# A change to a kernel

A Trainium2 kernel in Tile. Each change is traced through the code before it is run; then its result is given, and at the end why.

## The inputs

From the reference program:

~~~python
D_MODEL = 2048
BATCH = 1
SEQ = 512
DEPTH = 1
D_MIX = D_MODEL
D_SGU = D_MIX // 2
D_NA = D_MIX - D_SGU
SGU_CHUNK = 128
SGU_GROUP = 128
SGU_GROUPS = D_SGU // SGU_GROUP
NA_HEAD_DIM = 64
NA_HEADS = D_NA // NA_HEAD_DIM
GRID_W = 64
NA_KH_MAX = 8
NA_KW = 16
NA_QC = 16
NA_KC = NA_QC + NA_KW
IN_SPLITS = (D_SGU, 2 * D_SGU, 3 * D_SGU, 3 * D_SGU + D_NA, 3 * D_SGU + 2 * D_NA, 3 * D_SGU + 3 * D_NA)
D_IN = 3 * D_SGU + 4 * D_NA
DEEPNORM_ALPHA = (2 * DEPTH) ** 0.25
DEEPNORM_BETA = (8 * DEPTH) ** -0.25
ADA_SCALE = 0.1
LN_EPS = 1e-5
kernel_name = "hybrid_sgu_natten_deepnorm_adaln"
_first_inputs = setup_inputs
_narrow_inputs = setup_inputs
_drawn_inputs = setup_inputs
def setup_inputs(seed: int = 0) -> dict:
    key = jax.random.key(seed)
    ks = jax.random.split(key, 14)
    f32 = jnp.float32
    n = lambda k, s: jax.random.normal(k, s, f32)
    return {
        "x": n(ks[0], (BATCH, SEQ, D_MODEL)),
        "c": n(ks[1], (BATCH, D_MODEL)),
        "w_ada": n(ks[2], (DEPTH, D_MODEL, 3 * D_MODEL)) * (D_MODEL ** -0.5) * ADA_SCALE,
        "b_ada": n(ks[3], (DEPTH, 3 * D_MODEL)) * 0.01,
        "w_in": n(ks[4], (DEPTH, D_MODEL, D_IN)) * (D_MODEL ** -0.5),
        "sgu_norm_g": 1.0 + 0.02 * n(ks[5], (DEPTH, D_SGU)),
        "sgu_norm_b": 0.02 * n(ks[6], (DEPTH, D_SGU)),
        "w_spatial": n(ks[7], (DEPTH, SGU_GROUPS, SGU_CHUNK, SGU_CHUNK)) * (SGU_CHUNK ** -0.5),
        "b_spatial": 1.0 + 0.02 * n(ks[8], (DEPTH, SGU_GROUPS, SGU_CHUNK)),
        "rpb": 0.1 * n(ks[9], (DEPTH, NA_HEADS, 2 * NA_KH_MAX - 1, 2 * NA_KW - 1)),
        "w_out": n(ks[10], (DEPTH, D_MIX, D_MODEL)) * (D_MIX ** -0.5) * DEEPNORM_BETA,
        "ln_g": 1.0 + 0.02 * n(ks[11], (DEPTH, D_MODEL)),
        "ln_b": 0.02 * n(ks[12], (DEPTH, D_MODEL)),
    }
def setup_inputs(seed=0):
    import zlib
    import numpy as np
    out = dict(_first_inputs(seed))
    spreads = {}
    factors = {'b_ada': 8.0,
     'sgu_norm_g': 8.0,
     'sgu_norm_b': 8.0,
     'b_spatial': 8.0,
     'rpb': 8.0,
     'ln_g': 2.905,
     'ln_b': 2.906}
    for name, (base, spread) in spreads.items():
        noise = np.random.default_rng([zlib.crc32(name.encode()), seed]).standard_normal(out[name].shape)
        drawn = base * np.exp(spread * noise) if base else spread * noise
        out[name] = __import__('jax').numpy.asarray(drawn.astype(out[name].dtype))
    for name, factor in factors.items():
        out[name] = (out[name] * factor).astype(out[name].dtype)
    return out
def setup_inputs(seed=0):
    out = dict(_narrow_inputs(seed))
    wider = {'sgu_norm_g': 5.23,
     'sgu_norm_b': 5.03,
     'b_spatial': 5.85,
     'rpb': 4.42,
     'ln_g': 3.27,
     'ln_b': 3.27}
    for name, times in wider.items():
        mean = out[name].mean()
        out[name] = (mean + times * (out[name] - mean)).astype(out[name].dtype)
    return out
def setup_inputs(seed=0):
    import zlib
    import numpy as np
    out = dict(_drawn_inputs(seed))
    spreads = {}
    factors = {}
    for name, (base, spread) in spreads.items():
        noise = np.random.default_rng([zlib.crc32(name.encode()), seed]).standard_normal(out[name].shape)
        drawn = base * np.exp(spread * noise) if base else spread * noise
        out[name] = __import__('jax').numpy.asarray(drawn.astype(out[name].dtype))
    for name, factor in factors.items():
        out[name] = (out[name] * factor).astype(out[name].dtype)
    return out
~~~

## The kernel

This version passes the check below.

~~~python
from contextlib import ExitStack
from itertools import chain
import concourse.bass as bass
import concourse.tile as tile
from concourse import mybir
from concourse.masks import make_identity
from concourse._compat import with_exitstack
F32 = mybir.dt.float32
F32R = mybir.dt.float32r
AF = mybir.ActivationFunctionType
ALU = mybir.AluOpType
AX = mybir.AxisListType
PSUM = bass.MemoryType.PSUM
P = 128
D = 2048
T = 512
NK = D // P
NT = T // P
ALPHA = 2.0 ** 0.25
EPS = 1e-5
DH = 64
RPB_LEN = 512
COL_U, COL_V, COL_ZA = 0, 1024, 2048
COL_Q, COL_K, COL_VB, COL_ZB = 3072, 4096, 5120, 6144
RAW = 4
RAWG = 2
ADA = 7
SETS = 3
V, U, ZA, VZ0, KQ0 = range(5)
SEGMENTS = [([0], [VZ0, V, U, ZA, KQ0]), ([1], [VZ0, V, U, ZA, KQ0]), ([2], [VZ0, V, U, ZA, KQ0]), ([3], [VZ0, V, U, ZA, KQ0]),
            ([4, 5], [VZ0, V, U, ZA, KQ0]), ([6, 7], [KQ0, U, V, VZ0, ZA])]
BEFORE_LAST = 5 * 6
FIRST_GATE = 56
AHEAD, PER_PAIR = 16, 16
LASTS = [1, 1, 0, 0, 0, 0, 1, 1]
PACE_FIRST = (1.7, 24)
PACES = [(1.05, 1), (1.2, 3.15), (1.2, 3.3), (1.2, 3.15)]
PACE_GATE = (1.6, 2)
PIECES = [768, 512, 512, 256]
QUERIES = [(0, 192), (64, 320), (192, 448), (320, 512)]
SLOTS = [0, 192, 448, 704, 896]
def run(main, side, pace=1, start=0, finish=True):
    for i, _ in enumerate(main):
        if i >= start:
            for _ in range(int((i - start + 1) / pace) - int((i - start) / pace)):
                next(side, None)
    for _ in side if finish else ():
        pass
@with_exitstack
def hybrid_kernel(ctx: ExitStack, tc: tile.TileContext, x, c, w_ada, b_ada_cols, b_gate, w_in,
                  sgu_g, sgu_b, w_sp, b_sp, rpb, band_mask, w_out, ln_g, ln_b, out):
    nc = tc.nc
    pin = tc.keep_in_program_order
    const = ctx.enter_context(tc.tile_pool(name="const", bufs=1))
    wst = ctx.enter_context(tc.tile_pool(name="wst", bufs=3))
    ps_m = ctx.enter_context(tc.tile_pool(name="ps_m", bufs=4, space=PSUM))
    ps_x = ExitStack()
    ps_a = ps_x.enter_context(tc.tile_pool(name="ps_a", bufs=1, space=PSUM))
    rings = {"x": [ps_x.enter_context(tc.tile_pool(name="ps_x", bufs=2, space=PSUM))], "m": [ps_m]}
    turn = [0]
    def bank(ring="x"):
        turn[0] += ring == "m"
        pool = rings[ring][turn[0] % 5 == 0 if len(rings[ring]) > 1 else 0]
        return pool.tile([P, T], F32, name="ps" + ring, tag=ring)
    x_v = x.rearrange("(n p) d -> n p d", p=P)
    out_v = out.rearrange("(n p) d -> n p d", p=P)
    w_in_v = w_in.rearrange("(k p) n -> p k n", p=P)
    w_out_v = w_out.rearrange("(k p) n -> p k n", p=P)
    w_ada_v = w_ada.rearrange("(k p) n -> p k n", p=P)
    c_sb = const.tile([P, NK], F32, name="c_sb")
    nc.sync.dma_start(out=c_sb, in_=c)
    bada = const.tile([P, 2, NK], F32, name="bada")
    nc.scalar.dma_start(out=bada, in_=b_ada_cols.rearrange("p (s k) -> p s k", s=2))
    nc.vector.tensor_scalar(out=bada[:, 1, :], in0=bada[:, 1, :], scalar1=1.0, scalar2=None, op0=ALU.add)
    ones = const.tile([P, P], F32R, name="ones")
    nc.vector.memset(ones.bitcast(F32), 1.0)
    one = ones.bitcast(F32)[:, 0:1]
    gb = const.tile([P, 2, 8], F32, name="gb")
    nc.scalar.dma_start(out=gb[:, 0, :], in_=sgu_g)
    nc.scalar.dma_start(out=gb[:, 1, :], in_=sgu_b)
    mask = const.tile([P, 160], F32, name="mask")
    nc.scalar.dma_start(out=mask, in_=band_mask)
    nc.scalar.activation(out=c_sb, in_=c_sb, func=AF.Silu)
    ident = const.tile([P, P], F32, name="ident")
    make_identity(nc, ident)
    mhalf = const.tile([P, 16], F32, name="mhalf")
    nc.vector.memset(mhalf, -0.5)
    h_hi = const.tile([P, NK, T], F32R, name="h_hi")
    h_lo = const.tile([P, NK, T], F32R, name="h_lo")
    gate1 = const.tile([P, D], F32, name="gate1")
    def tok(t):
        return slice(t * P, (t + 1) * P)
    def rsqrt_var(var, n, rstd):
        t = wst.tile([P, n], F32, name="vareps", tag="vareps", bufs=2)
        nc.vector.tensor_scalar(out=t, in0=var, scalar1=EPS, scalar2=None, op0=ALU.add)
        nc.gpsimd.tensor_tensor(out=rstd, in0=t, in1=mhalf[:, :n], op=ALU.pow)
    plan = []
    loaded = []
    ready = []
    at = [0, 0]
    ada_before, ada_tiles, ada_load = [], [], [None]
    hold = [None]
    depth = [SETS]
    def plan_group(src, pieces, ks, lo):
        for k0 in ks:
            plan.append((src, k0, pieces, lo))
    def gate_part(step):
        return step // 2, slice((step % 2) * 1024, (step % 2 + 1) * 1024)
    def pump():
        while True:
            gate = at[0] < len(plan) and isinstance(plan[at[0]], int)
            room = (RAWG if gate else RAW - 1) - sum(g == gate for g, _ in loaded)
            w_room = at[0] < len(plan) and room > 0
            a_room = bool(ada_before) and len(ada_tiles) < ADA
            if a_room and (ada_before[0] <= at[0] or not w_room):
                ada_load[0](ada_tiles)
                ada_before.pop(0)
            elif w_room and (not ada_before or ada_before[0] > at[0]):
                load_w()
            else:
                return
    def load_w():
        what = plan[at[0]]
        at[0] += 1
        if isinstance(what, int):
            j, cs = gate_part(what)
            raw = hold[0].tile([P, 1024], F32, name="rawg", tag="rawg", bufs=RAWG)
            nc.sync.dma_start(out=raw, in_=w_ada_v[:, j, 2 * D + cs.start:2 * D + cs.stop])
        else:
            src, k0, pieces, _ = what
            raw = wst.tile([P, 1024], F32, name="raw", tag="raw", bufs=RAW)
            o = 0
            for c0, w in pieces:
                nc.sync.dma_start(out=raw[:, o:o + 2 * w].rearrange("p (k w) -> p k w", k=2), in_=src[:, k0:k0 + 2, c0:c0 + w])
                o += 2 * w
        loaded.append((isinstance(what, int), raw))
    def split_w():
        pump()
        if not loaded:
            load_w()
        what = plan[at[1]]
        at[1] += 1
        raw = loaded.pop(0)[1]
        if isinstance(what, int):
            j, cs = gate_part(what)
            pin(nc.vector.scalar_tensor_tensor(out=gate1[:, cs], in0=raw, scalar=c_sb[:, j:j + 1], in1=gate1[:, cs],
                                               op0=ALU.mult, op1=ALU.add))
            return
        src, k0, pieces, lo = what
        shape = [P, 1024]
        if src is w_out_v and pieces[0][0] >= T:
            c0, w = pieces[0]
            half = raw.rearrange("p (k w) -> p k w", k=2)
            nc.vector.tensor_tensor(out=half, in0=half, in1=gate1[:, c0:c0 + w].rearrange("p (o w) -> p o w", o=1).to_broadcast([P, 2, w]), op=ALU.mult)
        if len(plan) - 6 < at[1] <= len(plan) - 2:
            hi = hold[0].tile(shape, F32R, name="khi", tag="khi", bufs=4)
            low = hold[0].tile(shape, F32R, name="klo", tag="klo", bufs=4)
        else:
            if at[1] <= BEFORE_LAST and at[1] % (SETS + 1) == 0:
                hi, low = [hold[0].tile(shape, F32R, name=n, tag="extra", bufs=2) for n in ("xhi", "xlo")]
            else:
                hi = wst.tile(shape, F32R, name="whi", tag="whi", bufs=SETS)
                low = wst.tile(shape, F32R, name="wlo", tag="wlo", bufs=SETS)
        nc.scalar.copy(out=hi, in_=raw)
        eng = nc.gpsimd if lo == "pool" else nc.vector
        eng.tensor_tensor(out=low, in0=raw, in1=hi.bitcast(F32), op=ALU.subtract)
        ready.append((hi, low, k0, [w for _, w in pieces]))
    def split_halves():
        chunks = []
        for n in range(4):
            if n < 2:
                pump()
                _, k0, pieces, _ = plan[at[1]]
                at[1] += 1
                raw = loaded.pop(0)[1]
                hi, low = [wst.tile([P, 1024], F32R, name=name, tag=name, bufs=SETS) for name in ("whi", "wlo")]
                chunks.append((raw, hi, low, k0, [w for _, w in pieces]))
            raw, hi, low, k0, widths = chunks[n % 2]
            raw_k, hi_k, low_k = [t.rearrange("p (c k w) -> p k c w", k=2, w=widths[0])[:, n // 2] for t in (raw, hi, low)]
            pin(nc.scalar.copy(out=hi_k, in_=raw_k))
            pin(nc.gpsimd.tensor_tensor(out=low_k, in0=raw_k, in1=hi_k.bitcast(F32), op=ALU.subtract))
            if n >= 2:
                ready.append((hi, low, k0, widths))
            yield
    def next_ws(n):
        while at[1] < len(plan) and len(ready) < depth[0] + (at[1] < BEFORE_LAST):
            split_w()
        return [ready.pop(0) for _ in range(n)]
    def next_w():
        return next_ws(1)[0]
    def mm3(ps, wl, i, kl, chan_major, first, last, part=slice(0, T), of=lambda i: slice(i, T, 4)):
        hi, lo, k0, widths = wl
        kk = k0 + kl
        col, o = i * P if chan_major else part.start, 0
        for w in widths:
            if col < w:
                break
            col, o = col - w, o + 2 * w
        cs = slice(o + kl * w + col, o + kl * w + (col + P if chan_major else part.stop))
        if chan_major:
            trip = ((hi[:, cs], h_hi[:, kk, :]), (hi[:, cs], h_lo[:, kk, :]), (lo[:, cs], h_hi[:, kk, :]))
        else:
            t_hi, t_lo = h_hi[:, kk, of(i)], h_lo[:, kk, of(i)]
            trip = ((t_hi, hi[:, cs]), (t_hi, lo[:, cs]), (t_lo, hi[:, cs]))
        for j, (a, b) in enumerate(trip):
            nc.tensor.matmul(ps, lhsT=a, rhs=b, start=first and j == 0, stop=last and j == 2)
    def mm_vz(ps, wl, i, kl, first, last):
        if i >= 2:
            mm3(ps, wl, i, kl, True, first, last)
            return
        hi, lo, k0, (w, _) = wl
        cs = slice(kl * w, (kl + 1) * w)
        for t in range(2):
            a_hi, a_lo = [h[:, k0 + kl, tok(2 * i + t)] for h in (h_hi, h_lo)]
            for j, (a, b) in enumerate(((a_hi, hi), (a_hi, lo), (a_lo, hi))):
                nc.tensor.matmul(ps[:, t * w:(t + 1) * w], lhsT=a, rhs=b[:, cs], start=first and t == 0 and j == 0,
                                 stop=last and t == 1 and j == 2)
    def project(kind, evac):
        pss = [bank("m") for _ in range(4)]
        for ch in range(8):
            wl = next_w()
            for i in range(4):
                for kl in range(2):
                    ends = ch + kl == 0, ch == 7 and kl == 1
                    if kind == "vz":
                        mm_vz(pss[i], wl, i, kl, *ends)
                    else:
                        mm3(pss[i], wl, i, kl, kind == "c", *ends)
                if ch == 7:
                    evac(i, pss[i])
                yield
    KQS = [[(COL_K + q * 256, 256), (COL_Q + q * 256, 256)] for q in range(4)]
    VZS = [[(COL_VB + q * 256, 256), (COL_ZB + q * 256, 256)] for q in range(4)]
    EVEN = list(range(0, NK, 2))
    firsts = {V: [(COL_V, 512)], U: [(COL_U, 512)], ZA: [(COL_ZA, 512)], VZ0: VZS[0], KQ0: KQS[0]}
    for pairs, order in SEGMENTS:
        for q in order:
            plan_group(w_in_v, firsts[q], [2 * pair for pair in pairs], "pool")
    for q in range(1, 4):
        for pieces in (VZS[q], KQS[q]):
            for k in EVEN:
                plan_group(w_in_v, pieces, [k], "pool" if k == 12 else "dve")
    for col in (COL_V, COL_U, COL_ZA):
        plan_group(w_in_v, [(col + 512, 512)], EVEN, "dve")
    for step in range(32):
        plan.insert(FIRST_GATE + (step // 2) * 5 + 3 * (step % 2), step)
    for cg in range(4):
        plan_group(w_out_v, [(cg * 512, 512)], [8, 10, 12, 14, 0, 2, 4, 6], "dve")
    ya = ctx.enter_context(tc.tile_pool(name="ya", bufs=1))
    y_a0 = ya.tile([P, 4, T], F32, name="y_a0")
    y_a0 = [y_a0[:, i, :] for i in range(4)]
    res = []
    def vz_products(wl, last, evac=None):
        for i in range(4):
            for kl in range(2):
                mm_vz(res[i], wl, i, kl, False, last and kl == 1)
            if last:
                evac(i, res[i])
            yield
    mid = ExitStack()
    spool = mid.enter_context(tc.tile_pool(name="spool", bufs=1))
    def room(i, dtype=F32):
        return spool.tile([P, 1024], dtype, name="s", tag=f"s{i}")
    def four(*rooms):
        return [t[:, i * T:(i + 1) * T] for t in map(room, rooms) for i in range(2)]
    acc_v = four(0, 1)
    acc_z = four(2, 3)
    yb = mid.enter_context(tc.tile_pool(name="yb", bufs=1))
    y_b = [[t[:, i, :] for i in range(4)] for t in [yb.tile([P, 4, T], F32, name=f"y_b{i}") for i in range(2)]]
    accs = {V: (acc_v, False), U: (y_a0, True), ZA: (acc_z, True), KQ0: (y_b[1], True)}
    scratch = [gate1[:, i * T:(i + 1) * T] for i in range(4)]
    with tc.tile_pool(name="ph1", bufs=1) as ph1:
        hold[0] = ph1
        ada_groups = [(0, 1), (1, 1)] + [(k, 2) for k in EVEN[1:]]
        ada_plan = [(k0, nk, j0, 4 // nk) for k0, nk in ada_groups for j0 in range(0, NK, 4 // nk)]
        ada_at = [0]
        def load_ada(tiles):
            k0, nk, j0, step = ada_plan[ada_at[0]]
            ada_at[0] += 1
            w = nk * P
            wt = ph1.tile([P, step, 2, w], F32, name="wada", tag="ada", bufs=ADA)
            for s in range(2):
                nc.sync.dma_start(out=wt[:, :, s, :],
                                  in_=w_ada_v[:, j0:j0 + step, s * D + k0 * P:s * D + k0 * P + w])
            tiles.append(wt)
        ada_load[0] = load_ada
        for k0, nk in ada_groups:
            ada_before += [2 if k0 == 1 else 5 * k0 // 2 - 2 * (k0 > 2)] * (4 * nk)
        def ada_next():
            if not ada_tiles:
                pump()
            return ada_tiles.pop(0)
        modc = ph1.tile([P, 2, NK], F32, name="modc")
        zeros = h_lo[:, NK - 1, :P]
        nc.vector.memset(zeros.bitcast(F32), 0.0)
        xt = ph1.tile([P, NT, D], F32, name="xt")
        acc_ps = [ps_a.tile([P, T], F32, name=f"ada{i}") for i in range(2)]
        def ada_both(kk, rows):
            acc = acc_ps[0][:, :2 * P].rearrange("p (s w) -> p s w", s=2)
            even = scratch[0][:, :2 * P].rearrange("p (s w) -> p s w", s=2)
            pc = acc_ps[1][:, T - 2:]
            for j0 in range(0, NK, 4):
                wt = ada_next()
                for j in range(j0, j0 + 4):
                    cj = c_sb[:, j:j + 1]
                    if j % 4 in rows:
                        for s in range(2):
                            pin(nc.tensor.matmul(pc[:, s:s + 1], lhsT=wt[:, j - j0, s, :], rhs=cj, start=j == rows[0] and s == 0,
                                                 stop=False, skip_group_check=True))
                    elif j == 0:
                        nc.vector.tensor_scalar(out=acc, in0=wt[:, j - j0], scalar1=cj, scalar2=None, op0=ALU.mult)
                    else:
                        nc.vector.scalar_tensor_tensor(out=even if j == NK - 2 else acc, in0=wt[:, j - j0], scalar=cj, in1=acc,
                                                       op0=ALU.mult, op1=ALU.add)
                pump()
                yield
            for s in range(2):
                pin(nc.tensor.matmul(pc[:, s:s + 1], lhsT=even[:, s, :], rhs=one, start=False, stop=s == 1, skip_group_check=True))
            nc.vector.tensor_tensor(out=modc[:, :, kk:kk + 1], in0=pc.rearrange("p (s k) -> p s k", s=2), in1=bada[:, :, kk:kk + 1], op=ALU.add)
            yield
        def ada_vector(k0, nk, before=()):
            w, step = nk * P, 4 // nk
            even, both = [t[:, :2 * w].rearrange("p (s w) -> p s w", s=2) for t in scratch[:2]]
            accs = [t[:, :2 * w].rearrange("p (s w) -> p s w", s=2) for t in acc_ps]
            for j0 in range(0, NK, step):
                wt = ada_next()
                for j in range(j0, j0 + step):
                    cj, acc = c_sb[:, j:j + 1], accs[j % 2]
                    if j < 2:
                        nc.vector.tensor_scalar(out=acc, in0=wt[:, j - j0], scalar1=cj, scalar2=None, op0=ALU.mult)
                    else:
                        nc.vector.scalar_tensor_tensor(out=even if j == NK - 2 else acc, in0=wt[:, j - j0], scalar=cj, in1=acc,
                                                       op0=ALU.mult, op1=ALU.add)
                pump()
                yield
                if j0 == 2 * (k0 > 4):
                    yield from before
            nc.vector.tensor_tensor(out=both, in0=accs[1], in1=even, op=ALU.add)
        def ada_end(k0, nk):
            pc = acc_ps[0][:, T - 2:] if nk == 1 else bank()[:, :4]
            pc = pc.rearrange("p (s k) -> p s k", s=2)
            for s in range(2):
                for i in range(nk):
                    nc.tensor.matmul(pc[:, s, i:i + 1], lhsT=scratch[1][:, (nk * s + i) * P:(nk * s + i + 1) * P], rhs=one, start=True, stop=True)
            nc.vector.tensor_tensor(out=modc[:, :, k0:k0 + nk], in0=pc, in1=bada[:, :, k0:k0 + nk], op=ALU.add)
            yield
            for kk in range(k0, k0 + nk):
                make_h(kk, nk == 1)
                yield
        def make_h(kk, direct=False):
            xn = xt[:, :, kk * P:(kk + 1) * P]
            h_hi_k, h_lo_k = [h[:, kk, :].rearrange("p (n k) -> p n k", n=NT) for h in (h_hi, h_lo)]
            sc, bi = modc[:, 1, kk:kk + 1], modc[:, 0, kk:kk + 1]
            if direct:
                nc.scalar.activation(out=h_hi_k, in_=xn, func=AF.Identity, scale=sc, bias=bi)
                xn, x_k = scratch[2].rearrange("p (n k) -> p n k", n=NT), xn
                pin(nc.vector.tensor_scalar(out=xn, in0=x_k, scalar1=sc, scalar2=bi, op0=ALU.mult, op1=ALU.add))
            else:
                nc.scalar.activation(out=xn, in_=xn, func=AF.Identity, scale=sc, bias=bi)
                nc.scalar.copy(out=h_hi_k, in_=xn)
            nc.vector.tensor_tensor(out=h_lo_k, in0=xn, in1=h_hi_k.bitcast(F32), op=ALU.subtract)
        def prepare():
            for kk, rows in ((0, (1, 3)), (1, (3,))):
                yield from ada_both(kk, rows)
                make_h(kk, True)
                yield
            before = iter(())
            for k0 in EVEN[1:]:
                yield from ada_vector(k0, 2, before)
                yield
                before = ada_end(k0, 2)
            yield from before
        prep = prepare()
        def advance(n):
            for _ in range(n):
                next(prep, None)
        mv = ph1.tile([P, NT, 2], F32, name="mv")
        rstd = ph1.tile([P, NT], F32, name="rstd")
        for n in range(NT):
            for i in range(0, D, 1024):
                nc.sync.dma_start(out=xt[:, n, i:i + 1024], in_=x_v[n][:, i:i + 1024])
        def statistics(n):
            st = ph1.tile([P, 4, 6], F32, name="st", tag="st", bufs=2)
            for i in range(4):
                nc.vector.bn_stats(out=st[:, i, :], in_=xt[:, n, i * T:(i + 1) * T])
            nc.vector.bn_aggr(out=mv[:, n, :], in_=st)
            nc.vector.tensor_scalar(out=mv[:, n, 0:1], in0=mv[:, n, 0:1], scalar1=-1.0, scalar2=None, op0=ALU.mult)
            nc.vector.tensor_scalar(out=mv[:, n, 1:2], in0=mv[:, n, 1:2], scalar1=EPS, scalar2=None, op0=ALU.add)
        def inverse(n):
            nc.gpsimd.tensor_tensor(out=rstd[:, n:n + 1], in0=mv[:, n, 1:2], in1=mhalf[:, 0:1], op=ALU.pow)
        def normalise(n):
            xn = xt[:, n, :]
            for q in range(4):
                cs = slice(q * T, (q + 1) * T)
                eng = nc.vector if n >= 2 and q % 2 == 0 else nc.gpsimd
                pin(eng.tensor_scalar(out=xn[:, cs], in0=xn[:, cs], scalar1=mv[:, n, 0:1], scalar2=rstd[:, n:n + 1],
                                      op0=ALU.add, op1=ALU.mult))
                pt = bank("m").rearrange("p (i k) -> p i k", i=4)
                for i in range(4):
                    nc.tensor.transpose(pt[:, i, :], xn[:, q * T + i * P:q * T + (i + 1) * P], ident)
                nc.scalar.copy(out=xn[:, cs].rearrange("p (i k) -> p i k", i=4), in_=pt)
                yield
        for n in range(NT):
            statistics(n)
            if n:
                for _ in normalise(n - 1):
                    pass
            inverse(n)
        lasts = normalise(NT - 1)
        for what in LASTS:
            next(prep if what else lasts, None)
        halves = split_halves()
        for what in (0, 1, 0, 1, 0, 0):
            next(prep if what else halves)
        res += [bank("m") for _ in range(4)]
        turn[0] = 4
        def sum_evac(q, i, ps, seg):
            acc = accs[q][0][i]
            if seg == 0:
                nc.scalar.copy(out=acc, in_=ps)
            elif q == ZA and seg < 4:
                part = scratch[2 + i % 2]
                nc.scalar.copy(out=part, in_=ps)
                nc.gpsimd.tensor_tensor(out=acc, in0=part, in1=acc, op=ALU.add)
            else:
                nc.vector.tensor_tensor(out=acc, in0=ps, in1=acc, op=ALU.add)
        def sums(q, wls, i, seg):
            ps = bank()
            for n, wl in enumerate(wls):
                for kl in range(2):
                    mm3(ps, wl, i, kl, accs[q][1], n + kl == 0, n == len(wls) - 1 and kl == 1)
                if n < len(wls) - 1:
                    yield
            sum_evac(q, i, ps, seg)
            yield
        def first_segment():
            wz, wv = next_ws(2)
            for i in range(4):
                mm_vz(res[i], wz, i, 0, True, False)
            two = [bank() for _ in range(2)]
            for i in range(2):
                mm3(two[i], wv, i, 0, False, True, False)
            for steps, n in ((4, 3), (1, 5), (1, 0)):
                advance(steps)
                for _ in range(n):
                    pin(nc.tensor.matmul(res[0], lhsT=zeros, rhs=h_hi[:, 0, :], start=False, stop=False))
            for i in range(4):
                mm_vz(res[i], wz, i, 1, False, False)
            yield
            for i in range(2):
                mm3(two[i], wv, i, 1, False, False, True)
                sum_evac(V, i, two[i], 0)
                yield
            for i in range(2, 4):
                yield from sums(V, [wv], i, 0)
            for q in SEGMENTS[0][1][2:]:
                wls = next_ws(1)
                for i in range(4):
                    yield from sums(q, wls, i, 0)
        def segment(s):
            pairs, order = SEGMENTS[s]
            for q in order:
                if q == VZ0:
                    for _ in pairs:
                        yield from vz_products(next_w(), False)
                else:
                    wls = next_ws(len(pairs))
                    for i in range(4):
                        yield from sums(q, wls, i, s)
        steps, taken, total = 0, 0, 12 * (len(EVEN) - 1)
        for s in range(len(SEGMENTS) - 1):
            for _ in (segment(s) if s else first_segment()):
                steps += 1
                at_least = steps * 14 / AHEAD if steps <= AHEAD else 14 + (steps - AHEAD) * 12 / PER_PAIR
                while taken < min(total, int(at_least)):
                    advance(1)
                    taken += 1
        advance(total)
    ps_x.close()
    ps_x = ExitStack()
    rings["x"][0] = ps_x.enter_context(tc.tile_pool(name="ps_x1", bufs=4, space=PSUM))
    def sgu(half, v, y, wsT, bs, sv):
        hs = slice(half * 512, (half + 1) * 512)
        flat = wsT
        wsT, bs, sv = [t.rearrange("p (g q) -> p g q", g=4) for t in (wsT, bs, sv)]
        nc.scalar.dma_start(out=wsT, in_=w_sp[:, half * 4:(half + 1) * 4, :])
        nc.scalar.dma_start(out=bs, in_=b_sp[:, hs].rearrange("o (g p) -> o g p", g=4).to_broadcast([P, 4, P]))
        for n in range(4):
            mvs = wst.tile([P, 4, 2], F32, name="mvs", tag="mvs", bufs=2)
            rs = wst.tile([P, 4], F32, name="rss", tag="rss", bufs=2)
            st = wst.tile([P, 4, 6], F32, name="sts", tag="sts", bufs=2)
            for g in range(4):
                nc.vector.bn_stats(out=st[:, g, :], in_=v[n][:, tok(g)])
                nc.vector.bn_aggr(out=mvs[:, g, :], in_=st[:, g, :])
            rsqrt_var(mvs[:, :, 1], 4, rs)
            yield
            for g in range(4):
                nc.vector.tensor_scalar(out=v[n][:, tok(g)], in0=v[n][:, tok(g)], scalar1=mvs[:, g, 0:1],
                                        scalar2=rs[:, g:g + 1], op0=ALU.subtract, op1=ALU.mult)
            yield
        ps = bank()
        nc.tensor.matmul(ps, lhsT=ones.bitcast(F32), rhs=flat, start=True, stop=True)
        for g in range(4):
            nc.vector.scalar_tensor_tensor(out=bs[:, g, :], in0=ps[:, tok(g)], scalar=gb[:, 1, half * 4 + g:half * 4 + g + 1], in1=bs[:, g, :],
                                           op0=ALU.mult, op1=ALU.add)
        yield
        for g in range(4):
            ps = bank()
            for n in range(4):
                nc.tensor.matmul(ps[:, tok(n)], lhsT=v[n][:, tok(g)], rhs=wsT[:, g, :], start=True, stop=True)
            nc.vector.scalar_tensor_tensor(out=sv, in0=ps.rearrange("p (n q) -> p n q", n=4), scalar=gb[:, 0, half * 4 + g:half * 4 + g + 1],
                                           in1=bs[:, g:g + 1, :].to_broadcast([P, 4, P]), op0=ALU.mult, op1=ALU.add)
            yg = y[g].rearrange("p (q n) -> p n q", n=4)
            nc.vector.tensor_tensor(out=yg, in0=sv, in1=yg, op=ALU.mult)
            yield
    att_ctx = ExitStack()
    att = att_ctx.enter_context(tc.tile_pool(name="att", bufs=2))
    hold[0] = att
    def evac_kq(kq):
        k2, klo, q2 = kq
        half = [slice(0, 64), slice(64, 128)]
        def f(i, ps):
            pr = i % 2
            for hd in range(2):
                own, other = half[hd], half[1 - hd]
                if i < 2:
                    t = k2[:, 2 * pr + hd, :]
                    nc.scalar.copy(out=t[own], in_=ps[own])
                    nc.scalar.copy(out=t[other], in_=ps[own])
                    nc.vector.tensor_tensor(out=klo[own, 2 * pr + hd, :], in0=ps[own], in1=t[own].bitcast(F32), op=ALU.subtract)
                else:
                    t = q2[:, 2 * pr + hd, :]
                    nc.scalar.copy(out=t[own], in_=ps[own])
                    nc.vector.tensor_tensor(out=t[other], in0=ps[own], in1=t[own].bitcast(F32), op=ALU.subtract)
        return f
    def y_slot(qi, pr):
        return y_b[qi // 2][(qi % 2) * 2 + pr]
    def evac_vz(qi, vb):
        def f(i, ps):
            if i >= 2:
                nc.scalar.activation(out=y_slot(qi, i - 2), in_=ps, func=AF.Silu)
            else:
                nc.scalar.copy(out=vb[:, 2 * i:2 * i + 2, :], in_=ps.rearrange("p (t c) -> p t c", t=2))
        return f
    v_hi = att.tile([P, 4, 4, P], F32R, name="v_hi", bufs=1)
    v_lo = att.tile([P, 4, 4, 64], F32R, name="v_lo", bufs=1)
    nc.vector.memset(v_hi[:, :, :, 64:].bitcast(F32), 1.0)
    klo = att.tile([P, 4, T], F32R, name="klo", bufs=1)
    for hd in range(2):
        nc.gpsimd.memset(klo[64 - 64 * hd:128 - 64 * hd, hd::2, :].bitcast(F32), 0.0)
    def attention(qi, kq, vb):
        k2, klo, q2 = kq
        def scores(pr, hd, s, top):
            h = 2 * pr + hd
            tt = att.tile([P, 256], F32, name="tt", tag="tt")
            nc.scalar.dma_start(out=tt, in_=rpb[qi * 4 + h])
            bm = att.tile([P, 640], F32, name="bm", tag="bm", bufs=2)
            for o, j0, n in ((0, 64, 192), (192, 0, 256), (448, 0, 192)):
                bmv, ttv = [t.rearrange("p (j r) -> p j r", r=4) for t in (bm[:, o:o + n], tt[:, j0:j0 + n])]
                nc.gpsimd.tensor_tensor(out=bmv, in0=ttv, in1=mask[:, o // 4:(o + n) // 4].rearrange("p (j o) -> p j o", o=1)
                                        .to_broadcast([P, n // 4, 4]), op=ALU.add)
            yield
            for half in range(2):
                ps = bank()
                o = SLOTS[2 * half]
                for t in range(2 * half, 2 * half + 2):
                    po = ps[:, SLOTS[t] - o:SLOTS[t + 1] - o]
                    q, keys = slice(*QUERIES[t]), tok(t)
                    nc.tensor.matmul(po, lhsT=k2[:, h, keys], rhs=q2[:, h, q], start=True, stop=False)
                    nc.tensor.matmul(po, lhsT=klo[:, h, keys], rhs=q2[:, h, q], start=False, stop=True)
                nc.vector.scalar_tensor_tensor(out=s[:, o:o + 448], in0=ps[:, :448], scalar=DH ** -0.5,
                                               in1=bm[:, 192 * half:192 * half + 448], op0=ALU.mult, op1=ALU.add)
                yield
            twice = s[:, 64:832].rearrange("p (i b k) -> p i b k", i=3, b=2)
            nc.vector.tensor_tensor(out=top[:, 64:448].rearrange("p (i k) -> p i k", i=3), in0=twice[:, :, 0], in1=twice[:, :, 1], op=ALU.max)
            nc.gpsimd.tensor_copy(out=ends(top), in_=ends(s))
            yield
        def ends(a):
            n = a.shape[-1] // 64
            return a.rearrange("p (i k) -> p i k", k=64)[:, 0:n:n - 1]
        def maxima(top, out):
            nc.vector.transpose(out, top)
            r = att.tile([P, 32], F32, name="r", tag="rr", bufs=1)
            nc.vector.tensor_reduce(out=r, in_=out.rearrange("p (b k) -> p b k", k=32), axis=AX.X, op=ALU.max)
            yield
            g = att.tile([32, 4, 32], F32, name="g", tag="g", bufs=1)
            for q in range(4):
                nc.vector.tensor_copy(out=g[:, q], in_=r[32 * q:32 * q + 32])
            m = att.tile([P, 32], F32, name="m", tag="m", bufs=1)
            nc.vector.tensor_reduce(out=m[0:32], in_=g.rearrange("p q b -> p b q"), axis=AX.X, op=ALU.max)
            for q in range(1, 4):
                nc.vector.tensor_copy(out=m[32 * q:32 * q + 32], in_=m[0:32])
            nc.scalar.copy(out=top.rearrange("p (b k) -> p b k", k=32), in_=m.rearrange("p (b o) -> p b o", o=1).to_broadcast([P, 32, 32]))
            yield
            yield
            nc.vector.transpose(out, top)
            yield
        def shift(s, m):
            twice = s[:, 64:832].rearrange("p (i b k) -> p i b k", i=3, b=2)
            mid = m[:, 64:448].rearrange("p (i o k) -> p i o k", i=3, o=1).to_broadcast([P, 3, 2, P])
            nc.gpsimd.tensor_tensor(out=twice, in0=twice, in1=mid, op=ALU.subtract)
            nc.gpsimd.tensor_tensor(out=ends(s), in0=ends(s), in1=ends(m), op=ALU.subtract)
        def values(pr, hd, hi, lo, sums):
            h = 2 * pr + hd
            ps = bank()
            for t in range(4):
                q, sl = slice(*QUERIES[t]), slice(SLOTS[t], SLOTS[t + 1])
                nc.tensor.matmul(ps[:, q], lhsT=v_hi[:, t, h, :], rhs=hi[:, sl], start=t == 0, stop=False, skip_group_check=True)
                nc.tensor.matmul(ps[0:64, q], lhsT=v_lo[:, t, h, :], rhs=hi[:, sl], start=False, stop=False, skip_group_check=True)
                nc.tensor.matmul(ps[:, q], lhsT=v_hi[:, t, h, :], rhs=lo[:, sl], start=False, stop=t == 3, skip_group_check=True)
            nc.vector.transpose(sums, ps[64:128])
            return ps
        vv = vb.rearrange("p t (h c) -> p t h c", h=4)
        nc.scalar.copy(out=v_hi[:, :, :, 0:64], in_=vv)
        nc.vector.tensor_tensor(out=v_lo, in0=vv, in1=v_hi[:, :, :, 0:64].bitcast(F32), op=ALU.subtract)
        for pr in range(2):
            last = qi == 3 and pr == 1
            sc = [room(0), att.tile([P, 1024], F32, name="s", tag="vb", bufs=1) if last else room(1)]
            sc = [t[:, :SLOTS[4]] for t in sc]
            x = att.tile([P, 2, 2 * T], F32, name="x", tag="hi", bufs=1)
            for hd in range(2):
                yield from scores(pr, hd, sc[hd], x[:, 0, hd * T:(hd + 1) * T])
            yield from maxima(x[:, 0], x[:, 1])
            for hd in range(2):
                shift(sc[hd], x[:, 1, hd * T:(hd + 1) * T])
                yield
            prob = []
            hi = att.tile([P, 2, 2 * T], F32R, name="hi", tag="hi", bufs=1)
            for hd, sh in enumerate(sc):
                hih, loh = hi[:, hd, :SLOTS[4]], room((2, 0 if last else 3)[hd], F32R)[:, :SLOTS[4]]
                prob.append((hih, loh))
                nc.scalar.activation(out=sh, in_=sh, func=AF.Exp)
                yield
                nc.scalar.copy(out=hih, in_=sh)
                yield
                nc.gpsimd.tensor_tensor(out=loh, in0=sh, in1=hih.bitcast(F32), op=ALU.subtract)
                yield
            yield
            yield
            w = att.tile([P, T], F32, name="w", tag="w", bufs=1)
            pss = []
            for hd in range(2):
                pss.append(values(pr, hd, *prob[hd], w[64 * hd:64 * hd + 64]))
                yield
            rec = att.tile([P, 16, 1], F32, name="rec", tag="r", bufs=1)
            nc.vector.reciprocal(out=rec, in_=w.rearrange("p (b k) -> p b k", k=32)[:, :, 0:1])
            wide = att.tile([P, T], F32, name="wide", tag="hi", bufs=1)
            nc.scalar.copy(out=wide.rearrange("p (b k) -> p b k", k=32), in_=rec.to_broadcast([P, 16, 32]))
            yield
            nc.vector.transpose(w, wide)
            for hd in range(2):
                wh = w[64 * hd:64 * hd + 64]
                nc.vector.tensor_tensor(out=wh, in0=pss[hd][0:64], in1=wh, op=ALU.mult)
            yield
            nc.gpsimd.tensor_tensor(out=y_slot(qi, pr), in0=w, in1=y_slot(qi, pr), op=ALU.mult)
            yield
    def kq_tile():
        return (att.tile([P, 4, T], F32R, name="k2", tag="k2", bufs=1), klo,
                att.tile([P, 4, T], F32R, name="q2", tag="q2", bufs=1))
    def vb_tile():
        return att.tile([P, 4, 256], F32, name="vb", tag="vb", bufs=1)
    vb, kq = vb_tile(), kq_tile()
    def last_segment():
        pairs, order = SEGMENTS[-1]
        for q in order:
            pss = None if q == VZ0 else [bank() for _ in range(4)]
            for n, pair in enumerate(pairs):
                wl, last = next_w(), n == len(pairs) - 1
                if q == VZ0:
                    yield from vz_products(wl, last, evac_vz(0, vb))
                    continue
                for i in range(4):
                    for kl in range(2):
                        mm3(pss[i], wl, i, kl, accs[q][1], n + kl == 0, last and kl == 1)
                    if last:
                        acc = accs[q][0][i]
                        nc.vector.tensor_tensor(out=acc, in0=pss[i], in1=acc, op=ALU.add)
                        if q == KQ0:
                            evac_kq(kq)(i, acc)
                        elif q == ZA:
                            nc.scalar.activation(out=acc, in_=acc, func=AF.Silu)
                            nc.vector.tensor_tensor(out=y_a0[i], in0=y_a0[i], in1=acc, op=ALU.mult)
                        else:
                            nc.scalar.activation(out=acc, in_=acc, func=AF.Gelu)
                    yield
    def gating():
        yield from sgu(0, acc_v, y_a0, *scratch[:2], y_b[0][3])
        nc.gpsimd.memset(gate1, 0.0)
        nc.scalar.dma_start(out=gate1[0:1, :], in_=b_gate)
    first_gating = gating()
    run(last_segment(), first_gating, *PACE_FIRST, finish=False)
    ps_x.close()
    rings["x"][0] = ctx.enter_context(tc.tile_pool(name="ps_x2", bufs=3, space=PSUM))
    rings["m"].append(ctx.enter_context(tc.tile_pool(name="ps_m5", bufs=1, space=PSUM)))
    for qi in range(1, 4):
        side = attention(qi - 1, kq, vb)
        if qi == 1:
            side = chain(first_gating, side)
        vb = vb_tile()
        def both():
            yield from project("vz", evac_vz(qi, vb))
            yield from project("c", evac_kq(next_kq))
        next_kq = kq = kq_tile()
        run(both(), side, *PACES[qi - 1])
    def gate_sum(pool):
        for i in range(4):
            part = gate1[:, i * T:(i + 1) * T]
            hi, lo = [pool.tile([P, T], F32R, name=f"g{n}", tag=f"g{n}", bufs=2) for n in ("hi", "lo")]
            nc.scalar.copy(out=hi, in_=part)
            nc.vector.tensor_tensor(out=lo, in0=part, in1=hi.bitcast(F32), op=ALU.subtract)
            yield
            pg = bank()
            nc.tensor.matmul(pg, lhsT=ones, rhs=hi, start=True, stop=False)
            nc.tensor.matmul(pg, lhsT=ones, rhs=lo, start=False, stop=True)
            nc.vector.tensor_scalar(out=part, in0=pg, scalar1=1.0, scalar2=None, op0=ALU.add)
            yield
    last_att = attention(3, kq, vb)
    v1, y_a1 = [], []
    def gelu_to(tiles, rooms):
        def f(i, ps):
            if i % 2 == 0:
                tiles.extend(four(rooms[i // 2]))
            nc.scalar.activation(out=tiles[i], in_=ps, func=AF.Gelu)
        return f
    def last_two():
        yield from project("t", gelu_to(v1, (1, 3)))
        yield from project("c", gelu_to(y_a1, (0, 2)))
    run(last_two(), last_att, *PACES[3])
    att_ctx.close()
    with tc.tile_pool(name="sg1", bufs=1) as sg:
        gtiles = [sg.tile([P, 512], F32, name=f"sgp{i}") for i in range(3)]
        def gate_and_sgu():
            yield from sgu(1, v1, y_a1, *gtiles)
            yield from gate_sum(sg)
        def evac_za(i, ps):
            zt = sg.tile([P, T], F32, name="zt", tag="zt", bufs=2)
            nc.scalar.activation(out=zt, in_=ps, func=AF.Silu)
            nc.vector.tensor_tensor(out=y_a1[i], in0=y_a1[i], in1=zt, op=ALU.mult)
        run(project("c", evac_za), gate_and_sgu(), *PACE_GATE)
        for i, y in enumerate(y_b[0] + y_b[1] + y_a0 + y_a1):
            hi, lo = h_hi[:, i, :], h_lo[:, i, :]
            nc.scalar.copy(out=hi, in_=y)
            nc.vector.tensor_tensor(out=lo, in0=y, in1=hi.bitcast(F32), op=ALU.subtract)
    mid.close()
    with tc.tile_pool(name="ph3", bufs=1) as ph3:
        xr = ph3.tile([P, NT, D], F32, name="xr")
        for n in range(NT):
            nc.scalar.dma_start(out=xr[:, n, :], in_=x_v[n])
        gl = ph3.tile([P, D], F32, name="gl")
        bl = ph3.tile([P, D], F32, name="bl")
        nc.scalar.dma_start(out=gl, in_=ln_g.to_broadcast([P, D]))
        nc.scalar.dma_start(out=bl, in_=ln_b.to_broadcast([P, D]))
        st = ph3.tile([P, NT, 5, 6], F32, name="st3")
        mv = ph3.tile([P, NT, 2], F32, name="mv3")
        rs = ph3.tile([P, NT], F32, name="rs3")
        hold[0] = ph3
        def evac_o(t, c0, ps, n):
            cs = slice(c0, c0 + ps.shape[-1])
            tmp = ps
            if c0 < T:
                tmp = ph3.tile([P, T], F32, name="tmpo", tag="tmpo", bufs=2)[:, :ps.shape[-1]]
                nc.vector.tensor_tensor(out=tmp, in0=ps, in1=gate1[:, cs], op=ALU.mult)
            nc.vector.scalar_tensor_tensor(out=xr[:, t, cs], in0=xr[:, t, cs], scalar=ALPHA, in1=tmp, op0=ALU.mult, op1=ALU.add)
            nc.vector.bn_stats(out=st[:, t, n, :], in_=xr[:, t, cs])
        def finish(t):
            nc.vector.bn_aggr(out=mv[:, t, :], in_=st[:, t, :5 if t == NT - 1 else 4])
            rsqrt_var(mv[:, t, 1:2], 1, rs[:, t:t + 1])
            for o in range(0, D, 1024):
                cs = slice(o, o + 1024)
                nc.vector.scalar_tensor_tensor(out=xr[:, t, cs], in0=xr[:, t, cs], scalar=mv[:, t, 0:1], in1=gl[:, cs],
                                               op0=ALU.subtract, op1=ALU.mult)
            o = 0
            for n, w in enumerate(PIECES if t == NT - 1 else [1024, 1024]):
                cs = slice(o, o + w)
                nc.vector.scalar_tensor_tensor(out=xr[:, t, cs], in0=xr[:, t, cs], scalar=rs[:, t:t + 1], in1=bl[:, cs],
                                               op0=ALU.mult, op1=ALU.add)
                (nc.scalar if n % 2 else nc.sync).dma_start(out=out_v[t][:, cs], in_=xr[:, t, cs])
                o += w
        def out_w(ch):
            wl = next_w()
            return wl[:2] + (2 * ch,) + wl[3:]
        WHOLE, HALVES = [slice(0, T)], [slice(0, T // 2), slice(T // 2, T)]
        for cg in range(4):
            last = cg == 3
            parts = [HALVES if last and t == NT - 1 else WHOLE for t in range(NT)]
            pss = [[bank("m")[:, :p.stop - p.start] for p in parts[t]] for t in range(NT)]
            def products(t, i, wl, ch):
                for kl in range(2):
                    mm3(pss[t][i], wl, t, kl, False, ch + kl == 0, ch == 7 and kl == 1, parts[t][i], tok)
            def evac(t, i):
                evac_o(t, cg * T + parts[t][i].start, pss[t][i], cg + i)
            early = 2 if last else 8
            for ch in range(early):
                wl = out_w(ch)
                for t in range(NT):
                    for i in range(len(parts[t])):
                        products(t, i, wl, ch)
                    if ch == 7:
                        evac(t, 0)
            if last:
                depth[0] = 5
                kept = [None] * 8
                for t in range(NT):
                    for i in range(len(parts[t])):
                        for ch in range(early, 8):
                            if kept[ch] is None:
                                kept[ch] = out_w(ch)
                            products(t, i, kept[ch], ch)
                        evac(t, i)
                    finish(t)
_INS = ["x", "c", "w_ada", "b_ada_cols", "b_gate", "w_in", "sgu_g", "sgu_b", "w_sp", "b_sp", "rpb", "band_mask", "w_out", "ln_g", "ln_b"]
def _band_mask(np):
    m = np.full((8, 16, 80), -1e30, np.float32)
    for c in range(16):
        for o, first, n, edge in ((0, 0, 24, range(8)), (24, -8, 32, ()), (56, -8, 24, range(8, 16))):
            for i in range(n):
                q = first + i
                if q in edge or -8 <= c - q <= 7:
                    m[:, c, o + i] = 0.0
    return np.broadcast_to(_keys(m).reshape(128, 10, 1, 8), (128, 10, 2, 8)).reshape(128, 160)
def _keys(a):
    rest = a.shape[2:]
    return a.reshape(4, 2, 2, 8, -1).transpose(2, 1, 3, 0, 4).reshape(128, *rest)
def _layout(inputs):
    import numpy as np
    a = {k: np.asarray(v) for k, v in inputs.items()}
    b_ada = a["b_ada"].reshape(3, 2048)
    rp = np.zeros((16, RPB_LEN), np.float32)
    rp[:, 16:16 + 480].reshape(16, 15, 32)[:, :, :31] = a["rpb"].reshape(16, 15, 31)
    rp = rp[:, ::-1]
    win = np.stack([rp[:, 248 - 32 * r - c:504 - 32 * r - c] for r in range(8) for c in range(16)])
    win = _keys(win.reshape(8, 16, 16 * 256)).reshape(128, 16, 4, 2, 4, 8)
    win = win.transpose(1, 0, 4, 3, 5, 2)
    w_sp = a["w_spatial"].reshape(8, 2, 8, 8, 2, 8, 8).transpose(5, 4, 6, 0, 2, 1, 3)
    return {
        "x": a["x"].reshape(4, 2, 8, 8, 2048).transpose(2, 1, 3, 0, 4).reshape(512, 2048),
        "c": a["c"].reshape(16, 128).T,
        "w_ada": a["w_ada"].reshape(2048, 6144),
        "b_ada_cols": b_ada[:2].reshape(32, 128).T,
        "b_gate": b_ada[2:3],
        "w_in": a["w_in"].reshape(2048, 7168),
        "sgu_g": a["sgu_norm_g"].reshape(8, 128).T,
        "sgu_b": a["sgu_norm_b"].reshape(8, 128).T,
        "w_sp": w_sp.reshape(128, 8, 128),
        "b_sp": a["b_spatial"].reshape(8, 2, 8, 8).transpose(0, 2, 1, 3).reshape(1, 1024),
        "rpb": win.reshape(16, 128, 256),
        "band_mask": _band_mask(np),
        "w_out": a["w_out"].reshape(2048, 2048),
        "ln_g": a["ln_g"].reshape(1, 2048),
        "ln_b": a["ln_b"].reshape(1, 2048),
    }
def kernel(**inputs):
    import numpy as _np
    import concourse.bacc as _bacc
    from concourse.bass_utils import run_bass_kernel_spmd as _run
    nc = _bacc.Bacc("TRN2", target_bir_lowering=False, num_devices=1, dynamic_dma_scratch_size=1024)
    laid = _layout(inputs)
    arrays, args = {}, []
    for name in _INS:
        a = _np.ascontiguousarray(laid[name])
        arrays[f"in_{name}_dram"] = a
        args.append(nc.dram_tensor(f"in_{name}_dram", a.shape, mybir.dt.from_np(a.dtype), kind="ExternalInput").ap())
    args.append(nc.dram_tensor("out_0_dram", (512, 2048), F32, kind="ExternalOutput").ap())
    with tile.TileContext(nc) as tc:
        hybrid_kernel(tc, *args)
    r = _run(nc, [arrays], core_ids=[0])
    out = r.results[0]["out_0_dram"].reshape(8, 2, 8, 4, 2048).transpose(3, 1, 0, 2, 4)
    return _np.ascontiguousarray(out).reshape(1, 512, 2048)
~~~

## The check

Each version is built for the chip and then run in the instruction-level simulator with its race detector on. The run must end, and the outputs must be finite and agree with the reference within bounds. A version can fail by a data race, a semaphore race, a deadlock, NaN or inf, wrong values, a read of memory that it has not written, or a refusal by the build. The simulator fills memory that was never written with NaN and refuses most reads of bytes that still belong to an earlier tile. Tile gives a tile its slot at its first write; tiles of one tag take their slots in the order in which the code first writes them, while other ready work may be reordered; a deadlock over slots is found when the kernel is built.

## Change 1, to the kernel above

~~~diff
--- before.py
+++ after.py
@@ -28,7 +28,7 @@
 SETS = 3
 V, U, ZA, VZ0, KQ0 = range(5)
 SEGMENTS = [([0], [VZ0, V, U, ZA, KQ0]), ([1], [VZ0, V, U, ZA, KQ0]), ([2], [VZ0, V, U, ZA, KQ0]), ([3], [VZ0, V, U, ZA, KQ0]),
-            ([4, 5], [VZ0, V, U, ZA, KQ0]), ([6, 7], [KQ0, U, V, VZ0, ZA])]
+            ([4], [VZ0]), ([4, 5], [V, U, ZA, KQ0]), ([5], [VZ0]), ([6, 7], [KQ0, U, V, VZ0, ZA])]
 BEFORE_LAST = 5 * 6
 FIRST_GATE = 56
 AHEAD, PER_PAIR = 16, 16
@@ -60,7 +60,7 @@
     turn = [0]
     def bank(ring="x"):
         turn[0] += ring == "m"
-        pool = rings[ring][turn[0] % 5 == 0 if len(rings[ring]) > 1 else 0]
+        pool = rings[ring][turn[0] % 5 == 3 if len(rings[ring]) > 1 else 0]
         return pool.tile([P, T], F32, name="ps" + ring, tag=ring)
     x_v = x.rearrange("(n p) d -> n p d", p=P)
     out_v = out.rearrange("(n p) d -> n p d", p=P)
~~~

### Trace

1. The diff, hunk by hunk.
 - `SEGMENTS`: the segment `([4, 5], [VZ0, V, U, ZA, KQ0])` becomes three: `([4], [VZ0])`, `([4, 5], [V, U, ZA, KQ0])`, `([5], [VZ0])`. It touches the order of `plan`, tags `raw`, `whi`, `wlo`, `extra`, segment numbers, reads of `h_hi`/`h_lo`, and the `res` banks.
 - `bank`: `turn[0] % 5 == 0` becomes `== 3`. It touches which "m" tile goes to the one-bank pool `ps_m5` and which go to the four banks of `ps_m`.

2. Does the plan still match its consumer? Items 1-20 are unchanged. Items 21-30 were VZ0(k8), VZ0(k10), V, U, ZA, KQ0 in twos. Now 21 is VZ0 k8, 22-23 V, 24-25 U, 26-27 ZA, 28-29 KQ0, 30 VZ0 k10. `segment(4)` pops 1, `segment(5)` pops 2 four times, `segment(6)` pops 1: the same order. The total stays 30, so `BEFORE_LAST` holds and `FIRST_GATE` = 56 and the `khi` range do not move.

3. Segment indices. `range(len(SEGMENTS) - 1)` gives s = 0..6, and `last_segment` takes `SEGMENTS[-1]`, still [6, 7]. `sum_evac` gets seg 5 where it got 4: `seg == 0` is false, `q == ZA and seg < 4` is false, so the Vector add is taken as before. No V, U, ZA or KQ0 sum runs at seg 4 or 6, so nothing is added twice or skipped.

4. Are `h_hi`/`h_lo` written before they are read? Segments 0-3 yield 17 + 20·3 = 77 steps. The old segment 4 yielded 8 + 32 = 40; the new ones 4 + 32 + 4 = 40, so the pace of `advance` is equal at every step. Pair 5 was first read after 4 yields (VZ0). Now `sums(V)` reads pair 4, yields, then reads pair 5: after 5 yields. The first read is later and pair 4's is unmoved. Before pair 6, `advance(total)` drains `prep`.

5. Sets of split weights. `next_ws` fills to 4 while `at[1] < 30`, then to 3.
 - Pop 21 with 21-24 ready; pop 22-23 after splitting 25; pop 24-25 after 26-27; pop 26-27 after 28-29.
 - Before popping 28-29, item 30 is split and the loop stops at three ready.
 - Before popping 30, items 31 and 32 are split; previously only 31 was split inside the segments.
 - Item 28 uses `extra`; `whi` takes 27, 29, 30, 31, 32. Item 31 takes 27's slot, 32 takes 29's, both sets already used in code. Item 32 is above 30, so the `extra` branch is off although 32 % 4 == 0. Item 33 takes 30's slot, split only at the last segment's first `next_w`, after `vz_products` of item 30. Every reuse waits only on earlier code.

6. Can the sync queue close a cycle with the `wada` loads? `pump` permits at most three unsplit `raw` tiles in four slots, so each load waits on a split already coded. `ada_next` on an empty list calls `pump`, which loads weights until the threshold or until `w_room` is gone, then an ada tile, so `pop(0)` finds one. The ada thresholds are 23 for k0 = 10 and 28 and 33 for 12 and 14; item 23, the first to need h of 10, is later than item 22 was. No cycle appears.

7. The `res` banks. Pairs 4 and 5 still add with `first` False and `last` False. V sums between them use the "x" ring's separate banks. The Trainium skill's PSUM page confines a `first_mm` clear to its own bank and quadrants, so the new interleaving leaves the VZ0 partial sums intact.

8. The "m" ring. `turn[0]` is 4 after `res`; "x" calls add 0. The first project has turns 5-8: old, 5 went to `ps_m5`; now 5, 6, 7 go to `ps_m` and 8 to `ps_m5`. Turns 5-7 wait for `res[0..2]`, evacuated in `last_segment`, which `run` finishes. Turns 9-12 are all `ps_m`: turn 9 reuses `res[3]`'s slot, 10-12 those of 5-7, evacuated. Turn 13 reuses `ps_m5` from 8, already evacuated.

9. The last trip needs five live tiles. Nine projects end at turn 40; cg 0-2 take 41-52, cg 3 takes 53-57. Turn 53 goes to `ps_m5` (last held by 48), 54-57 to the four `ps_m` slots of 49-52, all evacuated at cg 2. Any five consecutive turns hold one residue 3, so five distinct banks result. Banks total 4 + 3 + 1 = 8, unchanged.

10. Weighing. The riskiest new access is item 32's split inside the segments, into 29's slot; it is closed by KQ0's `sums` having consumed item 29 before the pop of item 30. Next is turn 5 waiting on `res[0]`, closed by `evac_vz(0, vb)`. Operands, sizes and arithmetic order stay the same. No fault remains; the forecast is a pass.

Verdict before the run: it passes the check (chance of passing: 94 in 100).

### Result

The version passed the check.

## Why change 1 passed

A near version read memory that it had not written, or went out of bounds:

~~~text
RuntimeError: Attempt to read data for sbuf tensor h_hi_90 (id: 13) accessed memory that's uninitialized
~~~

From that version to this one:

~~~diff
--- before.py
+++ after.py
@@ -29,5 +29,5 @@
 V, U, ZA, VZ0, KQ0 = range(5)
 SEGMENTS = [([0], [VZ0, V, U, ZA, KQ0]), ([1], [VZ0, V, U, ZA, KQ0]), ([2], [VZ0, V, U, ZA, KQ0]), ([3], [VZ0, V, U, ZA, KQ0]),
-            ([4, 5], [V, U, ZA, KQ0, VZ0]), ([6, 7], [KQ0, U, V, VZ0, ZA])]
+            ([4], [VZ0]), ([4, 5], [V, U, ZA, KQ0]), ([5], [VZ0]), ([6, 7], [KQ0, U, V, VZ0, ZA])]
 BEFORE_LAST = 5 * 6
 FIRST_GATE = 56
~~~

The weakest place is the first read of `h_hi` for k 10 and 11. They are written by `make_h`, whose calls are placed only by how often `advance` has run. The code gives 12 advances before pacing starts (4 in `LASTS`, 2 beside `halves`, 6 in `first_segment`), then `int(14 + (steps - AHEAD) * 12 / PER_PAIR)` more. Counting `prepare`'s yields, `make_h(10)` runs in advance 73 and `make_h(11)` in 74.

The near version began its segment with V. `sums` reads pair 4, yields once (step 78), then reads pair 5. By then 12 + 60 = 72 advances have run, so k 10 is unwritten: this fits the message's uninitialized `h_hi_90`, though the message names no index.

Here `([4], [VZ0])` puts four yields first, so pair 5 is read after step 82, with 12 + 63 = 75 advances. The kernel before the change read it after step 81, with 74, exactly enough. The deciding rule, that the write must be coded before the read, comes from the code and the check; the message confirms it. The later `([5], [VZ0])` is safe, and `advance(total)` finishes `prep` before pair 6.

On a chip. No chip run of this version is shown, and a pass in the simulator leaves that open.

The trace in hindsight. The forecast was right. Step 4 decided it: 77 steps before the segment, equal pacing, and pair 5 first read after 5 yields instead of 4. Its argument is relative to the kernel before the change, though; it never counted the advances that `make_h(11)` needs, 74, against the 75 available, and so missed how thin the margin is. Step 10 named item 32's split as the riskiest access, while the near version broke at the read of step 4. The pass settles, for the simulator, the doubts about weight sets, load order and "m" banks in steps 5, 6, 8 and 9.

To carry over. When segments are reordered while a side generator produces their operands at a pace set by step count, count the advances run before each first read against the advance that writes it; one leading group of four yields can decide it.
